# A change to a kernel

A Trainium2 kernel in Tile. Each change is traced through the code before it is run; then its result is given, and at the end why.

## The inputs

From the reference program:

~~~python
D_MODEL = 1024
BATCH = 1
SEQ = 512
DEPTH = 2
CHUNK = 64
QBLOCK = 128
N_A = DEPTH // 2
N_B = DEPTH - N_A
FOX_HEADS = 16
FOX_HEAD_DIM = 64
FOX_WIDTH = FOX_HEADS * FOX_HEAD_DIM
MLA_HEADS = 16
MLA_NOPE = 128
MLA_ROPE = 64
MLA_V = 128
KV_LORA = 256
Q_LORA = 768
ROPE_THETA = 10000.0
D_FF = 2816
CONV_W = 3
EPS = 1e-6
kernel_name = 'hybrid_fox_mla_yoco_convffn'
_drawn_inputs = setup_inputs
def setup_inputs(seed: int = 0) -> dict:
    key = jax.random.key(seed)
    ks = jax.random.split(key, 24)
    f32 = jnp.float32
    res = (2.0 * DEPTH) ** -0.5
    def nrm(k, shape, scale):
        return jax.random.normal(k, shape, f32) * scale
    def gain(k, shape):
        return 1.0 + 0.02 * jax.random.normal(k, shape, f32)
    w_fox_in = jnp.concatenate([
        nrm(ks[2], (N_A, D_MODEL, 3 * FOX_WIDTH), D_MODEL ** -0.5),
        nrm(ks[3], (N_A, D_MODEL, FOX_HEADS), 0.1 * D_MODEL ** -0.5)], axis=-1)
    return {
        'x': jax.random.normal(ks[0], (BATCH, SEQ, D_MODEL), f32),
        'fox_norm': gain(ks[1], (N_A, D_MODEL)),
        'w_fox_in': w_fox_in,
        'b_fox_f': jax.random.uniform(ks[4], (N_A, FOX_HEADS), f32, 1.0, 6.0),
        'w_fox_out': nrm(ks[5], (N_A, FOX_WIDTH, D_MODEL), FOX_WIDTH ** -0.5 * res),
        'kv_in_norm': gain(ks[6], (D_MODEL,)),
        'w_dkv': nrm(ks[7], (D_MODEL, KV_LORA + MLA_ROPE), D_MODEL ** -0.5),
        'kv_norm': gain(ks[8], (KV_LORA,)),
        'w_uk': nrm(ks[9], (KV_LORA, MLA_HEADS * MLA_NOPE), KV_LORA ** -0.5),
        'w_uv': nrm(ks[10], (KV_LORA, MLA_HEADS * MLA_V), KV_LORA ** -0.5),
        'mla_norm': gain(ks[11], (N_B, D_MODEL)),
        'w_dq': nrm(ks[12], (N_B, D_MODEL, Q_LORA), D_MODEL ** -0.5),
        'q_norm': gain(ks[13], (N_B, Q_LORA)),
        'w_uq': nrm(ks[14], (N_B, Q_LORA, MLA_HEADS * (MLA_NOPE + MLA_ROPE)), Q_LORA ** -0.5),
        'w_mla_out': nrm(ks[15], (N_B, MLA_HEADS * MLA_V, D_MODEL), (MLA_HEADS * MLA_V) ** -0.5 * res),
        'ffn_norm': gain(ks[16], (DEPTH, D_MODEL)),
        'w_ffn_in': nrm(ks[17], (DEPTH, D_MODEL, 2 * D_FF), D_MODEL ** -0.5),
        'ffn_conv_w': nrm(ks[18], (DEPTH, CONV_W, 2 * D_FF), CONV_W ** -0.5),
        'ffn_conv_b': nrm(ks[19], (DEPTH, 2 * D_FF), 0.01),
        'w_ffn_out': nrm(ks[20], (DEPTH, D_FF, D_MODEL), D_FF ** -0.5 * res),
        'final_norm': gain(ks[21], (D_MODEL,)),
    }
def setup_inputs(seed=0):
    import zlib
    import numpy as np
    out = dict(_drawn_inputs(seed))
    spreads = {}
    factors = {'fox_norm': 8.0,
     'kv_in_norm': 8.0,
     'kv_norm': 8.0,
     'mla_norm': 8.0,
     'q_norm': 8.0,
     'ffn_norm': 4.981,
     'ffn_conv_b': 8.0,
     'final_norm': 2.744}
    for name, (base, spread) in spreads.items():
        noise = np.random.default_rng([zlib.crc32(name.encode()), seed]).standard_normal(out[name].shape)
        drawn = base * np.exp(spread * noise) if base else spread * noise
        out[name] = __import__('jax').numpy.asarray(drawn.astype(out[name].dtype))
    for name, factor in factors.items():
        out[name] = (out[name] * factor).astype(out[name].dtype)
    return out
~~~

## The kernel

This version passes the check below.

~~~python
from contextlib import ExitStack
import concourse.bass as bass
import concourse.tile as tile
from concourse import mybir
from concourse._compat import with_exitstack
F32 = mybir.dt.float32
F32R = mybir.dt.float32r
AF = mybir.ActivationFunctionType
ALU = mybir.AluOpType
AX = mybir.AxisListType
PSUM = bass.MemoryType.PSUM
DRAM = bass.MemoryType.DRAM
P = 128
S = 512
NT = S // P
D = 1024
KD = D // P
DEPTH = 2
FH, FD = 16, 64
MH, MN, MR, MV = 16, 128, 64, 128
KVL, QL = 256, 768
KQ = QL // P
KL = KVL // P
DFF = 2816
KF = DFF // P
EPS = 1e-6
NEG = -1e38
BIG = 3e38
FSCALE = FD ** -0.5
MSCALE = (MN + MR) ** -0.5
G_FOX, G_FFN, G_KVIN, G_MLA, G_KV, G_Q, G_FIN, G_N = 0, 8, 24, 32, 40, 42, 48, 56
C_ID, C_MF, C_MM, C_COS, C_SIN, C_U, C_N = 0, 128, 640, 1152, 1664, 2176, 2688
VCH = (0, 384, 768, 1040)
FOX_FILL = {12: (4, (0,) * 4), 13: ((0, 0, 1, 1), (1,) * 4), 14: ((0, 1, 2, 2), (2,) * 4), 15: ((2,), (3,) * 7)}
MLA_FILL = {13: ((), ((0, 6),)), 14: (((0, 6),), ((0, 2), (1, 1))), 15: (((0, 1), (1, 2)), ((1, 5),))}
FIN_POOL = (6, 7)
ROPE_POOL = (0,)
@with_exitstack
def tile_kernel(ctx, tc, xT_d, gains_d, bf_d, const_d, conv_d, wv_d, wq_d, wk_d, wfo_d,
                wdq_d, wdkv_d, wuqn_d, wuqr_d, wuk_d, wuv_d, wmo_d, wfi_d, wfu_d, out_d):
    nc = tc.nc
    v, a, g, pe = nc.vector, nc.scalar, nc.gpsimd, nc.tensor
    cp = ctx.enter_context(tc.tile_pool(name="cp", bufs=1))
    wp = ctx.enter_context(tc.tile_pool(name="wp", bufs=2))
    bp = ctx.enter_context(tc.tile_pool(name="bp", bufs=3))
    ps = ctx.enter_context(tc.tile_pool(name="ps", bufs=3, space=PSUM))
    dp = ctx.enter_context(tc.tile_pool(name="dp", bufs=1, space=DRAM))
    cnt = [0]
    def T(pool, shape, dt, tag, bufs=None):
        cnt[0] += 1
        kw = {} if bufs is None else {"bufs": bufs}
        return pool.tile(shape, dt, tag=tag, name=f"{tag}_{cnt[0]}", **kw)
    def acc():
        return T(ps, [P, 512], F32, "acc", 3)
    def att():
        return T(ps, [P, 512], F32, "att", 5)
    def r2():
        return T(cp, [P, 512], F32, "r2", 3)
    def big(k, name):
        return T(bp, [P, 8, 2, S], F32R, "big", 3)[:, :k]
    def f(ap):
        return ap.bitcast(F32)
    def mm3(out, w, x, start, stop):
        (wh, wl), (xh, xl) = w, x
        pe.matmul(out, wh, xh, start=start, stop=False)
        pe.matmul(out, wh, xl, start=False, stop=False)
        pe.matmul(out, wl, xh, start=False, stop=stop)
    def load_w(src, shape, gain=None, eng=None, into=None):
        n = 1
        for s in shape[1:]:
            n *= s
        raw = T(wp, [P, 1024], F32, "raw", 3)[:, :n]
        nc.sync.dma_start(raw, src)
        if gain is not None:
            k, c = gain
            r3 = raw.rearrange("p (k c) -> p k c", c=n // k)
            g.tensor_tensor(out=r3, in0=r3, in1=c.unsqueeze(2).to_broadcast([P, k, n // k]), op=ALU.mult)
        if into is None:
            into = T(wp, [P, 1024], F32R, "whi", 2), T(wp, [P, 1024], F32R, "wlo", 2)
        hi, lo = (t[:, :n] for t in into)
        a.copy(hi, raw)
        (eng or v).tensor_tensor(out=lo, in0=raw, in1=f(hi), op=ALU.subtract)
        names = " ".join(f"d{i}" for i in range(len(shape) - 1))
        kw = {f"d{i}": shape[i + 1] for i in range(len(shape) - 1)}
        pat = f"p ({names}) -> p {names}"
        return hi.rearrange(pat, **kw), lo.rearrange(pat, **kw)
    gains = cp.tile([P, G_N], F32, name="gains")
    nc.scalar.dma_start(gains, gains_d)
    def gain(base, k):
        return gains[:, base + k:base + k + 1]
    xT = cp.tile([P, KD, S], F32, name="xT")
    idf = cp.tile([P, P], F32, name="idf")
    nc.gpsimd.dma_start(idf, const_d[:, C_ID:C_ID + P])
    bfb = cp.tile([P, FH], F32, name="bfb")
    nc.gpsimd.dma_start(bfb, bf_d)
    ones = cp.tile([P, P], F32, name="ones")
    v.memset(ones, 1.0)
    ones_r = cp.tile([P, P], F32R, name="ones_r")
    v.tensor_copy(ones_r, ones)
    mhalf = cp.tile([P, NT], F32, name="mhalf")
    v.memset(mhalf, -0.5)
    warm = cp.tile([P, 2], F32, name="warm")
    a.activation(warm, ones[:, 0:2], AF.Ln)
    class Squares:
        def __init__(self):
            self.sum = None
        def add(self, x_ap, eng):
            sq = r2()
            if eng is a:
                a.activation(sq, x_ap, AF.Square)
            else:
                eng.tensor_tensor(out=sq, in0=x_ap, in1=x_ap, op=ALU.mult)
            if self.sum is None:
                self.sum = sq
            else:
                g.tensor_tensor(out=self.sum, in0=self.sum, in1=sq, op=ALU.add)
    def rstd_of(parts_, n, tiles=range(NT), pt=None):
        pt = att() if pt is None else pt
        m = len(tiles)
        for j, t_ in enumerate(parts_):
            for c, i in enumerate(tiles):
                pe.matmul(pt[:, 2 * c:2 * c + 2], t_[:, i * P:(i + 1) * P], ones[:, 0:2], start=(j + c == 0),
                          stop=(j == len(parts_) - 1 and c == m - 1))
        r = T(cp, [P, NT], F32, "rstd", 3)[:, :m]
        v.tensor_scalar(out=r, in0=pt[:, 0:2 * m].rearrange("p (t two) -> p t two", two=2)[:, :, 0],
                        scalar1=1.0 / n, scalar2=EPS, op0=ALU.mult, op1=ALU.add)
        g.tensor_tensor(out=r, in0=r, in1=mhalf[:, :m], op=ALU.pow)
        return r
    def bcast_ps(r, m=NT):
        rh = T(cp, [P, NT], F32R, "rh", 2)[:, :m]
        rl = T(cp, [P, NT], F32, "rl", 2)[:, :m]
        v.tensor_copy(rh, r)
        v.tensor_tensor(out=rl, in0=r, in1=f(rh), op=ALU.subtract)
        pt = att()[:, :m * P]
        for j, part in enumerate((f(rh), rl)):
            d = T(cp, [P, 512], F32R, "r2", 3)[:, :m * P]
            for i in range(m):
                v.tensor_scalar(out=d[:, i * P:(i + 1) * P], in0=idf, scalar1=part[:, i:i + 1], scalar2=None, op0=ALU.mult)
            pe.matmul(pt, ones_r, d, start=(j == 0), stop=(j == 1))
        return pt
    def bcast(r, R=None):
        pt = bcast_ps(r)
        if R is None:
            R = T(cp, [P, S], F32, "R", 1)
        a.copy(R, pt)
        return R
    def split_x(dst, k, src, gn):
        if gn is None:
            a.copy(dst[:, k, 0, :], src)
            v.tensor_tensor(out=dst[:, k, 1, :], in0=src, in1=f(dst[:, k, 0, :]), op=ALU.subtract)
        else:
            a.activation(dst[:, k, 0, :], src, AF.Copy, scale=gn)
            v.scalar_tensor_tensor(out=dst[:, k, 1, :], in0=src, scalar=gn, in1=f(dst[:, k, 0, :]),
                                   op0=ALU.mult, op1=ALU.subtract)
    def parts(t, k, sl=slice(None)):
        return t[:, k, 0, sl], t[:, k, 1, sl]
    def attn_scores(p_pool, passes, mask):
        nm = T(p_pool, [P, NT], F32, "nm", 2)
        l = T(p_pool, [P, NT], F32, "l", 2)
        es = []
        for i in range(NT):
            n = (i + 1) * P
            s_ps = att()
            mms = passes(i, n)
            for j, (lt, rt) in enumerate(mms):
                pe.matmul(s_ps[:, :n], lt, rt, start=(j == 0), stop=(j == len(mms) - 1))
            e = T(p_pool, [P, n], F32, f"e{i}", 2)
            v.tensor_tensor_reduce(out=e, in0=s_ps[:, :n], in1=mask[:, S - n:], scale=-1.0, scalar=BIG,
                                   op0=ALU.add, op1=ALU.min, accum_out=nm[:, i:i + 1])
            a.activation(e, e, AF.Exp, scale=-1.0, bias=nm[:, i:i + 1], accum_out=l[:, i:i + 1])
            es.append(e)
        rl = T(p_pool, [P, NT], F32, "rl", 2)
        v.reciprocal(rl, l)
        for i in range(NT):
            v.tensor_scalar(out=es[i], in0=es[i], scalar1=rl[:, i:i + 1], scalar2=None, op0=ALU.mult)
        return es
    def attn_pT(p_pool, es):
        out = []
        for j in range(NT):
            w = S - j * P
            pt = att()
            for i in range(j, NT):
                pe.transpose(out=pt[:, (i - j) * P:(i - j + 1) * P], in_=es[i][:, j * P:(j + 1) * P], identity=idf)
            hi = T(p_pool, [P, w], F32R, f"pth{j}", 1)
            lo = T(p_pool, [P, w], F32R, f"ptl{j}", 1)
            a.copy(hi, pt[:, :w])
            v.tensor_tensor(out=lo, in0=pt[:, :w], in1=f(hi), op=ALU.subtract)
            out.append((hi, lo))
        return out
    def out_tile(pt, loads, nk, src):
        k = 0
        for load, kn in loads:
            wh, wl = load()
            for kk in range(kn):
                mm3(pt, (wh[:, kk, :], wl[:, kk, :]), src(k), k == 0, k == nk - 1)
                k += 1
                yield
    def out_proj(tile_of, gbase):
        xs = big(KD, "xs")
        squares = Squares()
        for d in range(KD):
            pt, steps = tile_of(d)
            for _ in steps:
                pass
            v.tensor_tensor(out=xT[:, d, :], in0=pt, in1=xT[:, d, :], op=ALU.add)
            split_x(xs, d, xT[:, d, :], None if gbase is None else gain(gbase, d))
            squares.add(xT[:, d, :], a if d == KD - 1 else g)
        return xs, squares
    class Rstd:
        def __init__(self, squares):
            self.squares, self.step, self.R, self.todo = squares, 0, None, []
        def after(self, evacuate):
            if self.R is None:
                self.todo.append(evacuate)
                if self.step == 0:
                    self.r = rstd_of([self.squares.sum], D)
                else:
                    self.R = bcast(self.r)
                    for e in self.todo:
                        e(self.R)
                self.step += 1
            else:
                evacuate(self.R)
    def ffn(layer, xs, squares, gbase):
        with tc.tile_pool(name=f"ffn{layer}", bufs=1, reuse_waits="tile") as fp:
            conv = T(fp, [P, KF, 2, 4], F32, "conv", 1)
            nc.gpsimd.dma_start(conv, conv_d[layer])
            act = [big(8, "act0"), big(8, "act1"), T(fp, [P, KF - 16, 2, S], F32R, "act2", 1)]
            rstd = Rstd(squares)
            cs = {}
            def evacuate(j, b, pt, R):
                u = T(fp, [P, S], F32, "u", 3)
                v.tensor_tensor(out=u, in0=pt, in1=R, op=ALU.mult)
                cw = conv[:, j, b, :]
                c = cs[b] = T(fp, [P, S], F32, f"c{b}", 2)
                a.activation(c, u, AF.Identity, scale=cw[:, 2:3], bias=cw[:, 3:4])
                for s in (1, 2):
                    v.scalar_tensor_tensor(out=c[:, s:], in0=u[:, :S - s], scalar=cw[:, 2 - s:3 - s],
                                           in1=c[:, s:], op0=ALU.mult, op1=ALU.add)
                if b == 1:
                    sg = T(fp, [P, S], F32, "sg", 2)
                    a.activation(sg, cs[0], AF.Silu)
                    v.tensor_tensor(out=sg, in0=sg, in1=cs[1], op=ALU.mult)
                    split_x(act[j // 8], j % 8, sg, None)
            for j in range(KF):
                for b in range(2):
                    wh, wl = load_w(wfi_d[layer, j, b], [P, KD, P])
                    pt = acc()
                    for k in range(KD):
                        mm3(pt, (wh[:, k, :], wl[:, k, :]), parts(xs, k), k == 0, k == KD - 1)
                    rstd.after(lambda R, j=j, b=b, pt=pt: evacuate(j, b, pt, R))
            chunks = ((0, 8), (8, 8), (16, 6))
            def load(d, c):
                k0, kn = chunks[c]
                return load_w(wfu_d[layer, d, :, k0 * P:(k0 + kn) * P], [P, kn, P])
            def src(k):
                return parts(act[k // 8], k % 8)
            def tile_of(d):
                pt = acc()
                return pt, out_tile(pt, [(lambda c=c: load(d, c), chunks[c][1]) for c in range(3)], KF, src)
            if layer < DEPTH - 1:
                return out_proj(tile_of, gbase)
            squares = Squares()
            for d in range(KD - 1):
                pt, steps = tile_of(d)
                for _ in steps:
                    pass
                v.tensor_tensor(out=xT[:, d, :], in0=pt, in1=xT[:, d, :], op=ALU.add)
                squares.add(xT[:, d, :], g)
            d, H = KD - 1, S // 2
            pts = [acc()[:, :H] for _ in range(2)]
            tail = r2()
            def half(c, w, h, k0=0, k1=8):
                for kk in range(k0, min(k1, chunks[c][1])):
                    k = chunks[c][0] + kk
                    xh, xl = src(k)
                    sl = slice(h * H, (h + 1) * H)
                    mm3(pts[h], (w[0][:, kk, :], w[1][:, kk, :]), (xh[:, sl], xl[:, sl]), k == 0, k == KF - 1)
            def add(h):
                sl = slice(h * H, (h + 1) * H)
                v.tensor_tensor(out=xT[:, d, sl], in0=pts[h], in1=xT[:, d, sl], op=ALU.add)
                a.activation(tail[:, sl], xT[:, d, sl], AF.Square)
            def factors(h):
                return rstd_of([squares.sum, tail], D, tiles=range(h * NT // 2, (h + 1) * NT // 2))
            def spread(r):
                R = bcast_ps(r, NT // 2)
                Rs = r2()[:, :H]
                a.copy(Rs, R)
                return R, Rs
            def finish(h, R, Rs):
                sl = slice(h * H, (h + 1) * H)
                for i in range(0, KD, 2):
                    o = T(fp, [P, 2, H], F32, "o", 6)
                    for e in range(2):
                        if i + e in FIN_POOL:
                            g.tensor_tensor(out=o[:, e, :], in0=xT[:, i + e, sl], in1=Rs, op=ALU.mult)
                            a.activation(o[:, e, :], o[:, e, :], AF.Copy, scale=gain(G_FIN, i + e))
                        else:
                            v.scalar_tensor_tensor(out=o[:, e, :], in0=xT[:, i + e, sl], scalar=gain(G_FIN, i + e),
                                                   in1=R, op0=ALU.mult, op1=ALU.mult)
                    nc.sync.dma_start(out_d[i:i + 2, :, sl].rearrange("d p t -> p d t"), o)
            w = load(d, 0)
            half(0, w, 0)
            half(0, w, 1)
            ws = [load(d, c) for c in (1, 2)]
            half(1, ws[0], 0)
            half(2, ws[1], 0)
            add(0)
            half(1, ws[0], 1, 0, 4)
            r = factors(0)
            half(1, ws[0], 1, 4, 8)
            half(2, ws[1], 1, 0, 1)
            R = spread(r)
            half(2, ws[1], 1, 1, 6)
            add(1)
            r = factors(1)
            finish(0, *R)
            finish(1, *spread(r))
    with tc.tile_pool(name="fx", bufs=1, reuse_waits="tile") as fp:
        mask = T(fp, [P, S], F32, "mask", 1)
        xraw = big(KD, "xraw")
        V = T(bp, [P, NT, FH, 2 * FD], F32R, "big", 3)
        squares = Squares()
        def load_v(c, kp):
            if c == 2:
                nc.sync.dma_start(xT[:, 2 * kp, :], xT_d[2 * kp])
            w = load_w(wv_d[c][kp], [P, 2, VCH[c + 1] - VCH[c]])
            if c == 2:
                nc.sync.dma_start(xT[:, 2 * kp + 1, :], xT_d[2 * kp + 1])
            return w
        def mm_v(c, kp, w, pts):
            n = VCH[c + 1] - VCH[c]
            for kk in range(2):
                k = 2 * kp + kk
                if c == 2:
                    split_x(xraw, k, xT[:, k, :], gain(G_FOX, k))
                    squares.add(xT[:, k, :], v if k % 2 else a)
                for t in range(NT):
                    xh, xl = parts(xraw, k, slice(t * P, (t + 1) * P))
                    o = pts[t][:, :n]
                    pe.matmul(o, xh, w[0][:, kk, :], start=(k == 0), stop=False)
                    pe.matmul(o, xh, w[1][:, kk, :], start=False, stop=False)
                    pe.matmul(o, xl, w[0][:, kk, :], start=False, stop=(k == KD - 1))
        def split_v(c, pts, rs):
            h0, h1 = VCH[c] // FD, min(VCH[c + 1], D) // FD
            for t in range(NT):
                vs = pts[t][:, :(h1 - h0) * FD].rearrange("p (h d) -> p h d", d=FD)
                vh = V[:, t, h0:h1, 0:FD]
                a.activation(vh, vs, AF.Copy, scale=rs[:, t:t + 1])
                v.scalar_tensor_tensor(out=V[:, t, h0:h1, FD:2 * FD], in0=vs, scalar=rs[:, t:t + 1], in1=f(vh),
                                       op0=ALU.mult, op1=ALU.subtract)
        def forget(pts, rs):
            z = T(fp, [P, NT, FH], F32, "z", 1)
            zn = T(fp, [P, NT, FH], F32, "zn", 1)
            for t in range(NT):
                v.scalar_tensor_tensor(out=z[:, t, :], in0=pts[t][:, D - VCH[2]:VCH[3] - VCH[2]],
                                       scalar=rs[:, t:t + 1], in1=bfb, op0=ALU.mult, op1=ALU.add)
            v.tensor_scalar(out=zn, in0=z, scalar1=-1.0, scalar2=None, op0=ALU.mult)
            v.tensor_tensor(out=zn, in0=z, in1=zn, op=ALU.max)
            a.activation(zn, zn, AF.Exp, scale=-1.0)
            a.activation(zn, zn, AF.Ln, bias=1.0)
            v.tensor_scalar(out=z, in0=z, scalar1=0.0, scalar2=None, op0=ALU.min)
            v.tensor_tensor(out=z, in0=z, in1=zn, op=ALU.subtract)
            return z
        cum_d = dp.tile([2, FH, 4, S], F32R, name="cum_d")
        def cumulate(z):
            cps = att()
            for t in range(NT):
                pe.matmul(cps[0:FH, t * P:S], z[:, t, :], U[:, 0:S - t * P], start=(t == 0), stop=(t == NT - 1))
            chi = T(fp, [P, S], F32R, "ptl0", 1)[0:FH]
            clo = T(fp, [P, S], F32R, "m1", 2)[0:FH]
            a.copy(chi, cps[0:FH, :])
            v.tensor_tensor(out=clo, in0=cps[0:FH, :], in1=f(chi), op=ALU.subtract)
            for r, src in ((0, chi), (1, clo)):
                nc.gpsimd.dma_start(cum_d[0, :, r, :], src)
                neg = T(fp, [P, S], F32R, "m2", 2)[0:FH]
                v.tensor_scalar(out=neg, in0=f(src), scalar1=-1.0, scalar2=None, op0=ALU.mult)
                nc.gpsimd.dma_start(cum_d[1, :, 2 + r, :], neg)
        def normalise(ks):
            for k in ks:
                t_ = r2()
                v.tensor_tensor(out=t_, in0=xT[:, k, :], in1=R, op=ALU.mult)
                split_x(xn, k, t_, gain(G_FOX, k))
        steps = [(c, kp) for c in (2, 0, 1) for kp in range(KD // 2)]
        w = load_v(*steps[0])
        U = T(fp, [P, S], F32, "e3", 2)
        nc.gpsimd.dma_start(U, const_d[:, C_U:C_U + S])
        nc.gpsimd.dma_start(mask, const_d[:, C_MF:C_MF + S])
        cst = T(fp, [P, S], F32R, "pth0", 1)[0:FH]
        v.memset(cst.bitcast(F32), 1.0)
        for r in (2, 3):
            nc.gpsimd.dma_start(cum_d[0, :, r, :], cst)
            nc.gpsimd.dma_start(cum_d[1, :, r - 2, :], cst)
        for i, (c, kp) in enumerate(steps):
            if kp == 0:
                pts = [acc() if t < (1 if c == 0 else 2) else att() for t in range(NT)]
            w_next = load_v(*steps[i + 1]) if i + 1 < len(steps) else None
            mm_v(c, kp, w, pts)
            w = w_next
            if (c, kp) == (2, 3):
                pts2 = pts
            elif (c, kp) == (0, 0):
                rs = rstd_of([squares.sum], D, pt=pts2[3][:, 504:512])
                split_v(2, pts2, rs)
                z = forget(pts2, rs)
            elif (c, kp) == (0, 1):
                R = bcast(rs)
                xn = big(KD, "xn")
            elif (c, kp) == (0, 2):
                cumulate(z)
            elif (c, kp) == (0, 3):
                split_v(0, pts, rs)
            elif c == 1:
                normalise((2 * kp, 2 * kp + 1))
        split_v(1, pts, rs)
        oT = big(KD, "oT")
        qs, ks = {}, {}
        def proj_q(j):
            wh, wl = load_w(wq_d[j], [P, KD, P], eng=g)
            pt = acc()
            for k in range(KD):
                mm3(pt, (wh[:, k, :], wl[:, k, :]), parts(xn, k), k == 0, k == KD - 1)
                if k < KD - 1:
                    yield
            for e in range(2):
                t1 = T(fp, [P, S], F32R, "t1", 4)
                t2 = T(fp, [P, S], F32R, "t2", 4)
                nc.gpsimd.dma_start(t2[64:68], cum_d[0, 2 * j + e])
                src = pt[64 * e:64 * e + 64, :]
                a.activation(t1[0:64], src, AF.Copy, scale=FSCALE)
                v.scalar_tensor_tensor(out=t1[64:128], in0=src, scalar=FSCALE, in1=f(t1[0:64]),
                                       op0=ALU.mult, op1=ALU.subtract)
                a.copy(t2[0:64], f(t1[0:64]))
                qs[2 * j + e] = t1, t2
            yield
        def proj_k(j):
            wh, wl = load_w(wk_d[j], [P, KD, P], eng=g)
            pt = acc()
            for k in range(KD):
                mm3(pt, (wh[:, k, :], wl[:, k, :]), parts(xn, k), k == 0, k == KD - 1)
                if k < KD - 1:
                    yield
            for e in range(2):
                m1 = T(fp, [P, S], F32R, "m1", 2)
                m2 = T(fp, [P, S], F32R, "m2", 2)
                nc.gpsimd.dma_start(m2[64:68], cum_d[1, 2 * j + e])
                src = pt[64 * e:64 * e + 64, :]
                a.copy(m1[0:64], src)
                v.tensor_tensor(out=m2[0:64], in0=src, in1=f(m1[0:64]), op=ALU.subtract)
                a.copy(m1[64:128], f(m1[0:64]))
                ks[2 * j + e] = m1, m2
            yield
        def scores(h):
            (t1, t2), (m1, m2) = qs.pop(h), ks.pop(h)
            def passes(i, n):
                sl = slice(i * P, (i + 1) * P)
                return [(t1[:, sl], m1[:, :n]), (t2[0:68, sl], m2[0:68, :n])]
            return attn_scores(fp, passes, mask)
        def values(h, pT, op_t):
            e = h % 2
            po = acc()
            for i in range(2):
                for j in range(NT):
                    pe.matmul(po[:, j * P:S], V[:, j, h, :], pT[j][i], start=(i + j == 0), stop=(i == 1 and j == NT - 1))
            tmp = r2()
            a.copy(tmp[0:64], po[64:128, :])
            v.tensor_tensor(out=op_t[64 * e:64 * e + 64, :], in0=po[0:64, :], in1=tmp[0:64], op=ALU.add)
        def wo_tile(d, pt, early):
            def load(c):
                tags = (("m1", 2), ("m2", 2)) if d == 4 else (("t1", 4), ("t2", 4))
                into = [T(fp, [P, S], F32R, t, n) for t, n in tags]
                return load_w(wfo_d[d, :, c * S:(c + 1) * S], [P, KD // 2, P], eng=g, into=into)
            loads = [(lambda c=c: load(c), KD // 2) for c in (0, 1)] if early else [(lambda: load_w(wfo_d[d], [P, KD, P]), KD)]
            return pt, out_tile(pt, loads, KD, lambda k: parts(oT, k))
        def fillers():
            for j in range(1, FH // 2):
                yield from proj_q(j)
                yield from proj_k(j)
        for u in (proj_q(0), proj_k(0)):
            for _ in u:
                pass
        es = {0: scores(0)}
        stream, ahead = fillers(), {}
        def fill(what):
            if isinstance(what, int):
                for _ in range(what):
                    next(stream)
            else:
                for d in what:
                    if d not in ahead:
                        ahead[d] = wo_tile(d, acc() if d < 2 else att(), d >= 2)
                    next(ahead[d][1])
        fill(12)
        for h in range(FH):
            if h + 1 < FH:
                es[h + 1] = scores(h + 1)
            fill(FOX_FILL.get(h, (4, 4))[0])
            pT = attn_pT(fp, es.pop(h))
            fill(FOX_FILL.get(h, (4, 4))[1])
            if h % 2 == 0:
                op_t = r2()
            values(h, pT, op_t)
            if h % 2:
                split_x(oT, h // 2, op_t, None)
        fill((4,) * 7)
        xs, squares = out_proj(lambda d: ahead[d] if d in ahead else wo_tile(d, acc(), False), G_FFN)
    xs, squares = ffn(0, xs, squares, None)
    with tc.tile_pool(name="ml", bufs=1, reuse_waits="tile") as mp:
        cosT = T(mp, [P, S], F32, "cosT", 1)
        sinT = T(mp, [P, S], F32, "sinT", 1)
        nc.gpsimd.dma_start(cosT, const_d[:, C_COS:C_COS + S])
        nc.gpsimd.dma_start(sinT, const_d[:, C_SIN:C_SIN + S])
        qc = T(bp, [P, KQ + KL, S], F32, "big", 3)
        rstd = Rstd(squares)
        def down(w_d, gbase, dst):
            wh, wl = load_w(w_d, [P, KD, P], gain=(KD, gains[:, gbase:gbase + KD]))
            pt = acc()
            for k in range(KD):
                mm3(pt, (wh[:, k, :], wl[:, k, :]), parts(xs, k), k == 0, k == KD - 1)
            rstd.after(lambda R: v.tensor_tensor(out=dst, in0=pt, in1=R, op=ALU.mult))
        def latents(base, nk, Rl, gbase):
            for k in range(nk):
                t_ = r2()
                v.tensor_tensor(out=t_, in0=qc[:, base + k, :], in1=Rl, op=ALU.mult)
                split_x(lat, base + k, t_, gain(gbase, k))
        def rope(A):
            c, t_ = r2(), r2()
            g.tensor_tensor(out=c, in0=A, in1=cosT, op=ALU.mult)
            for i in range(4):
                o, x = slice(32 * i, 32 * i + 32), slice(32 * (i ^ 1), 32 * (i ^ 1) + 32)
                (g if i in ROPE_POOL else v).tensor_tensor(out=t_[o], in0=A[x], in1=sinT[x], op=ALU.mult)
            v.tensor_tensor(out=A, in0=c, in1=t_, op=ALU.add)
        def split_ps(dst, pt, sc):
            a.activation(dst[:, 0, :], pt, AF.Copy, scale=sc)
            v.scalar_tensor_tensor(out=dst[:, 1, :], in0=pt, scalar=sc, in1=f(dst[:, 0, :]),
                                   op0=ALU.mult, op1=ALU.subtract)
        rot, tns, kns, Vs = {}, {}, {}, {}
        def mm_lat(w, k0, n):
            pt = acc()
            for k in range(n):
                mm3(pt, (w[0][:, k, :], w[1][:, k, :]), parts(lat, k0 + k), k == 0, k == n - 1)
            return pt
        def mm_rope(j):
            return mm_lat(load_w(wuqr_d[j], [P, KQ, P], eng=g), 0, KQ)
        def turn(pt):
            A = r2()
            a.activation(A, pt, AF.Copy, scale=MSCALE)
            rope(A)
            return A
        def split_rot(j, A):
            tr = T(mp, [P, 2, S], F32R, "tr", 1)
            for e in range(2):
                sl, ot = slice(64 * e, 64 * e + 64), slice(64 - 64 * e, 128 - 64 * e)
                a.copy(tr[sl, e, :], A[sl])
                v.tensor_tensor(out=tr[ot, e, :], in0=A[sl], in1=f(tr[sl, e, :]), op=ALU.subtract)
            rot[j] = tr
        def proj_q(h):
            pt = mm_lat(load_w(wuqn_d[h], [P, KQ, P], eng=g), 0, KQ)
            tns[h] = T(mp, [P, 2, S], F32R, "tn", 2)
            split_ps(tns[h], pt, MSCALE)
        def proj_k(h):
            pt = mm_lat(load_w(wuk_d[h], [P, KL, P], eng=g), KQ, KL)
            kns[h] = T(mp, [P, 2, S], F32R, "kn", 2)
            split_ps(kns[h], pt, 1.0)
        def proj_v(j):
            wh, wl = load_w(wuv_d[j], [P, KL, 2 * MV], eng=g)
            Vp = T(mp, [P, NT, 2, 2 * MV], F32R, "Vp", 1)
            for t in range(NT):
                o = acc()[:, :2 * MV]
                for k in range(KL):
                    xh, xl = parts(lat, KQ + k, slice(t * P, (t + 1) * P))
                    pe.matmul(o, xh, wh[:, k, :], start=(k == 0), stop=False)
                    pe.matmul(o, xh, wl[:, k, :], start=False, stop=False)
                    pe.matmul(o, xl, wh[:, k, :], start=False, stop=(k == KL - 1))
                a.copy(Vp[:, t, 0, :], o)
                v.tensor_tensor(out=Vp[:, t, 1, :], in0=o, in1=f(Vp[:, t, 0, :]), op=ALU.subtract)
            Vs[j] = Vp
        def mscores(h):
            tr, tn, kn, e = rot[h // 2], tns.pop(h), kns.pop(h), h % 2
            def passes(i, n):
                sl = slice(i * P, (i + 1) * P)
                return [(tn[:, 0, sl], kn[:, 0, :n]), (tn[:, 0, sl], kn[:, 1, :n]), (tn[:, 1, sl], kn[:, 0, :n]),
                        (tr[:, e, sl], mr[:, 0, :n]), (tr[:, e, sl], mr[:, 1, :n])]
            return attn_scores(mp, passes, mask)
        def mvalues(h, pT):
            e, Vp = h % 2, Vs[h // 2]
            po = acc()
            for i, c in ((0, 0), (0, 1), (1, 0)):
                for j in range(NT):
                    pe.matmul(po[:, j * P:S], Vp[:, j, c, e * MV:(e + 1) * MV], pT[j][i], start=(i + j + c == 0),
                              stop=(i == 1 and j == NT - 1))
            split_ps(oTs[h // 8][:, h % 8], po, 1.0)
        squares = Squares()
        for j in range(KQ):
            down(wdq_d[j], G_MLA, qc[:, j, :])
            if j:
                for i in ((0, 1) if j == 1 else (j,)):
                    squares.add(qc[:, i, :], a if i == KQ - 1 else g)
        lat = big(KQ + KL, "lat")
        down(wdkv_d[0], G_KVIN, qc[:, KQ, :])
        r = rstd_of([squares.sum], QL)
        down(wdkv_d[1], G_KVIN, qc[:, KQ + 1, :])
        latents(0, KQ, bcast(r, T(mp, [P, S], F32, "e3", 2)), G_Q)
        krt = r2()
        down(wdkv_d[KL], G_KVIN, krt)
        mask = T(cp, [P, S], F32, "R", 1)
        nc.gpsimd.dma_start(mask, const_d[:, C_MM:C_MM + S])
        squares = Squares()
        for k in range(KL):
            squares.add(qc[:, KQ + k, :], a if k else v)
        pt = mm_rope(0)
        proj_q(0)
        r = rstd_of([squares.sum], KVL)
        rope(krt)
        mr = T(mp, [P, 2, S], F32R, "mr", 1)
        a.copy(mr[:, 0, :], krt)
        v.tensor_tensor(out=mr[:, 1, :], in0=krt, in1=f(mr[:, 0, :]), op=ALU.subtract)
        proj_q(1)
        latents(KQ, KL, bcast(r, T(mp, [P, S], F32, "e3", 2)), G_KV)
        split_rot(0, turn(pt))
        proj_k(0)
        oTs = [big(8, "oT0"), big(8, "oT1")]
        def mo_tile(d, pt):
            return pt, out_tile(pt, [(lambda c=c: load_w(wmo_d[d, :, c * D:(c + 1) * D], [P, 8, P]), 8) for c in (0, 1)],
                                MH, lambda k: parts(oTs[k // 8], k % 8))
        ahead = {}
        def fill(d, n):
            if d not in ahead:
                ahead[d] = mo_tile(d, acc() if d == 0 else att())
            for _ in range(n):
                next(ahead[d][1])
        es = {0: mscores(0)}
        proj_k(1)
        proj_k(2)
        proj_q(2)
        for h in range(MH):
            more = h + 2 < MH
            if h + 1 < MH:
                es[h + 1] = mscores(h + 1)
            if h % 2 == 0:
                if more:
                    pt = mm_rope(h // 2 + 1)
                proj_v(h // 2)
                if more:
                    A = turn(pt)
            elif more:
                proj_q(h + 2)
            fill_mla = MLA_FILL.get(h, ((), ()))
            for d, n in fill_mla[0]:
                fill(d, n)
            pT = attn_pT(mp, es.pop(h))
            if more and h % 2 == 0:
                split_rot(h // 2 + 1, A)
            if h + 3 < MH:
                proj_k(h + 3)
                if h % 2:
                    proj_q(h + 3)
            for d, n in fill_mla[1]:
                fill(d, n)
            mvalues(h, pT)
        xs, squares = out_proj(lambda d: ahead[d] if d in ahead else mo_tile(d, acc()), G_FFN + KD)
    ffn(1, xs, squares, None)
def _constants():
    import numpy as np
    c = np.zeros((P, C_N), np.float32)
    i, j = np.arange(P)[:, None], np.arange(P)[None, :]
    c[:, C_ID:C_ID + P] = i == j
    c[:, C_MF + S - P:C_MF + S] = np.where(j <= i, 0.0, NEG)
    c[:, C_MM + S - 64:C_MM + S] = np.where(i < 64, NEG, 0.0)
    pos = np.arange(S, dtype=np.float32)
    inv = (np.float32(10000.0) ** (-np.arange(0, MR, 2, dtype=np.float32) / np.float32(MR))).astype(np.float32)
    ang = (inv[:, None] * pos[None, :]).astype(np.float32)
    cos, sin = np.cos(ang.astype(np.float64)), np.sin(ang.astype(np.float64))
    c[:, C_COS:C_COS + S] = np.concatenate([cos] * 4)
    c[:, C_SIN:C_SIN + S] = np.concatenate([sin, -sin] * 2)
    c[:, C_U:C_U + S] = i <= np.arange(S)[None, :]
    return c
def _layout(a):
    import numpy as np
    a = {k: np.asarray(x) for k, x in a.items()}
    def cols(w, c0, n):
        k = w.shape[0] // P
        return np.ascontiguousarray(w[:, c0:c0 + n].reshape(k, P, n).transpose(1, 0, 2)).reshape(P, k * n)
    def tiles(w, n=P):
        return np.stack([cols(w, c, n) for c in range(0, w.shape[1], n)])
    def vec(x):
        return x.reshape(-1, P).T
    o = {}
    o["xT"] = np.ascontiguousarray(a["x"][0].T).reshape(KD, P, S)
    o["gains"] = np.concatenate([vec(a["fox_norm"][0]), vec(a["ffn_norm"]), vec(a["kv_in_norm"]), vec(a["mla_norm"][0]),
                                 vec(a["kv_norm"]), vec(a["q_norm"][0]), vec(a["final_norm"])], axis=1)
    o["bf"] = np.broadcast_to(a["b_fox_f"], (P, FH))
    o["const"] = _constants()
    cw = np.concatenate([a["ffn_conv_w"], a["ffn_conv_b"][:, None]], axis=1)
    o["conv"] = cw.reshape(DEPTH, 4, 2, KF, P).transpose(0, 4, 3, 2, 1)
    w = a["w_fox_in"][0]
    wv = w[:, 2 * D:]
    for c in range(3):
        n = VCH[c + 1] - VCH[c]
        o[f"wv{c}"] = np.stack([cols(wv[2 * P * k:2 * P * (k + 1)], VCH[c], n) for k in range(KD // 2)])
    o["wq"] = tiles(w[:, :D])
    o["wk"] = tiles(w[:, D:2 * D])
    o["wfo"] = tiles(a["w_fox_out"][0])
    o["wdq"] = tiles(a["w_dq"][0])
    wd = a["w_dkv"]
    o["wdkv"] = tiles(np.concatenate([wd, wd[:, KVL:]], axis=1))
    uq = a["w_uq"][0].reshape(QL, MH, MN + MR)
    o["wuqn"] = tiles(uq[:, :, :MN].reshape(QL, MH * MN))
    o["wuqr"] = tiles(uq[:, :, MN:].reshape(QL, MH * MR))
    o["wuk"] = tiles(a["w_uk"])
    o["wuv"] = tiles(a["w_uv"], 2 * MV)
    o["wmo"] = tiles(a["w_mla_out"][0])
    o["wfi"] = np.stack([np.stack([tiles(x[:, :DFF]), tiles(x[:, DFF:])], axis=1) for x in a["w_ffn_in"]])
    o["wfu"] = np.stack([tiles(x) for x in a["w_ffn_out"]])
    return {k: np.ascontiguousarray(x, dtype=np.float32) for k, x in o.items()}
_ORDER = ["xT", "gains", "bf", "const", "conv", "wv", "wq", "wk", "wfo", "wdq", "wdkv", "wuqn", "wuqr", "wuk", "wuv", "wmo",
          "wfi", "wfu"]
def kernel(**inputs):
    import numpy as np
    import concourse.bacc as bacc
    from concourse.bass_utils import run_bass_kernel_spmd
    arrays = _layout(inputs)
    nc = bacc.Bacc("TRN2", target_bir_lowering=False, num_devices=1)
    aps = {}
    for name, x in arrays.items():
        aps[name] = nc.dram_tensor(f"in_{name}", x.shape, F32, kind="ExternalInput").ap()
    aps["wv"] = [aps[f"wv{c}"] for c in range(3)]
    out = nc.dram_tensor("out_xT", (KD, P, S), F32, kind="ExternalOutput").ap()
    with tile.TileContext(nc) as tc:
        tile_kernel(tc, *[aps[n] for n in _ORDER], out)
    r = run_bass_kernel_spmd(nc, [{f"in_{n}": x for n, x in arrays.items()}], core_ids=[0])
    got = r.results[0]["out_xT"]
    return np.ascontiguousarray(got.reshape(D, S).T)[None]
~~~

## The check

Each version is built for the chip and then run in the instruction-level simulator with its race detector on. The run must end, and the outputs must be finite and agree with the reference within bounds. A version can fail by a data race, a semaphore race, a deadlock, NaN or inf, wrong values, a read of memory that it has not written, or a refusal by the build. The simulator fills memory that was never written with NaN and refuses most reads of bytes that still belong to an earlier tile. Tile gives a tile its slot at its first write; tiles of one tag take their slots in the order in which the code first writes them, while other ready work may be reordered; a deadlock over slots is found when the kernel is built.

## Change 1, to the kernel above

~~~diff
--- before.py
+++ after.py
@@ -30,6 +30,7 @@
 MSCALE = (MN + MR) ** -0.5
 G_FOX, G_FFN, G_KVIN, G_MLA, G_KV, G_Q, G_FIN, G_N = 0, 8, 24, 32, 40, 42, 48, 56
 C_ID, C_MF, C_MM, C_COS, C_SIN, C_U, C_N = 0, 128, 640, 1152, 1664, 2176, 2688
+R2 = 4
 VCH = (0, 384, 768, 1040)
 FOX_FILL = {12: (4, (0,) * 4), 13: ((0, 0, 1, 1), (1,) * 4), 14: ((0, 1, 2, 2), (2,) * 4), 15: ((2,), (3,) * 7)}
 MLA_FILL = {13: ((), ((0, 6),)), 14: (((0, 6),), ((0, 2), (1, 1))), 15: (((0, 1), (1, 2)), ((1, 5),))}
@@ -55,7 +56,7 @@
     def att():
         return T(ps, [P, 512], F32, "att", 5)
     def r2():
-        return T(cp, [P, 512], F32, "r2", 3)
+        return T(cp, [P, 512], F32, "r2", R2)
     def big(k, name):
         return T(bp, [P, 8, 2, S], F32R, "big", 3)[:, :k]
     def f(ap):
@@ -93,18 +94,18 @@
     nc.gpsimd.dma_start(idf, const_d[:, C_ID:C_ID + P])
     bfb = cp.tile([P, FH], F32, name="bfb")
     nc.gpsimd.dma_start(bfb, bf_d)
-    ones = cp.tile([P, P], F32, name="ones")
+    ones = cp.tile([P, 2], F32, name="ones")
     v.memset(ones, 1.0)
     ones_r = cp.tile([P, P], F32R, name="ones_r")
-    v.tensor_copy(ones_r, ones)
+    v.memset(f(ones_r), 1.0)
     mhalf = cp.tile([P, NT], F32, name="mhalf")
     v.memset(mhalf, -0.5)
     warm = cp.tile([P, 2], F32, name="warm")
-    a.activation(warm, ones[:, 0:2], AF.Ln)
+    a.activation(warm, ones, AF.Ln)
     class Squares:
         def __init__(self):
             self.sum = None
-        def add(self, x_ap, eng):
+        def add(self, x_ap, eng, adder=None):
             sq = r2()
             if eng is a:
                 a.activation(sq, x_ap, AF.Square)
@@ -113,13 +114,13 @@
             if self.sum is None:
                 self.sum = sq
             else:
-                g.tensor_tensor(out=self.sum, in0=self.sum, in1=sq, op=ALU.add)
+                (adder or g).tensor_tensor(out=self.sum, in0=self.sum, in1=sq, op=ALU.add)
     def rstd_of(parts_, n, tiles=range(NT), pt=None):
         pt = att() if pt is None else pt
         m = len(tiles)
         for j, t_ in enumerate(parts_):
             for c, i in enumerate(tiles):
-                pe.matmul(pt[:, 2 * c:2 * c + 2], t_[:, i * P:(i + 1) * P], ones[:, 0:2], start=(j + c == 0),
+                pe.matmul(pt[:, 2 * c:2 * c + 2], t_[:, i * P:(i + 1) * P], ones, start=(j + c == 0),
                           stop=(j == len(parts_) - 1 and c == m - 1))
         r = T(cp, [P, NT], F32, "rstd", 3)[:, :m]
         v.tensor_scalar(out=r, in0=pt[:, 0:2 * m].rearrange("p (t two) -> p t two", two=2)[:, :, 0],
@@ -133,7 +134,7 @@
         v.tensor_tensor(out=rl, in0=r, in1=f(rh), op=ALU.subtract)
         pt = att()[:, :m * P]
         for j, part in enumerate((f(rh), rl)):
-            d = T(cp, [P, 512], F32R, "r2", 3)[:, :m * P]
+            d = T(cp, [P, 512], F32R, "r2", R2)[:, :m * P]
             for i in range(m):
                 v.tensor_scalar(out=d[:, i * P:(i + 1) * P], in0=idf, scalar1=part[:, i:i + 1], scalar2=None, op0=ALU.mult)
             pe.matmul(pt, ones_r, d, start=(j == 0), stop=(j == 1))
@@ -600,24 +601,25 @@
         down(wdkv_d[0], G_KVIN, qc[:, KQ, :])
         r = rstd_of([squares.sum], QL)
         down(wdkv_d[1], G_KVIN, qc[:, KQ + 1, :])
-        latents(0, KQ, bcast(r, T(mp, [P, S], F32, "e3", 2)), G_Q)
+        Rq = bcast(r, T(mp, [P, S], F32, "e3", 2))
+        squares = Squares()
+        for k in range(KL):
+            squares.add(qc[:, KQ + k, :], a, v)
+        latents(0, KQ, Rq, G_Q)
         krt = r2()
         down(wdkv_d[KL], G_KVIN, krt)
+        r = rstd_of([squares.sum], KVL)
         mask = T(cp, [P, S], F32, "R", 1)
         nc.gpsimd.dma_start(mask, const_d[:, C_MM:C_MM + S])
-        squares = Squares()
-        for k in range(KL):
-            squares.add(qc[:, KQ + k, :], a if k else v)
         pt = mm_rope(0)
+        latents(KQ, KL, bcast(r, T(mp, [P, S], F32, "e3", 2)), G_KV)
         proj_q(0)
-        r = rstd_of([squares.sum], KVL)
+        split_rot(0, turn(pt))
+        proj_q(1)
         rope(krt)
         mr = T(mp, [P, 2, S], F32R, "mr", 1)
         a.copy(mr[:, 0, :], krt)
         v.tensor_tensor(out=mr[:, 1, :], in0=krt, in1=f(mr[:, 0, :]), op=ALU.subtract)
-        proj_q(1)
-        latents(KQ, KL, bcast(r, T(mp, [P, S], F32, "e3", 2)), G_KV)
-        split_rot(0, turn(pt))
         proj_k(0)
         oTs = [big(8, "oT0"), big(8, "oT1")]
         def mo_tile(d, pt):
~~~

### Trace

1. The hunks in order.
 - `R2 = 4` is added and sets the bufs of tag `r2` in `r2()` and, later in the diff, in `bcast_ps`. This is one more 2048-byte slot per partition.
 - `ones` shrinks from [P,128] to [P,2]. `ones_r` is filled by `v.memset(f(ones_r), 1.0)`. `warm` and `rstd_of` read `ones` whole.
 - `Squares.add` gets an `adder`, with g as the default.
 - In the MLA block the KV squares move before `latents(0, ...)`, use a for the square and v for the add. Their `rstd_of` moves after the krt projection. The KV latents, `split_rot(0, turn(pt))`, `proj_q(1)` and `rope(krt)` are reordered.

2. Space in `cp`, in bytes per partition with 32-byte padding: gains 224, xT 16384, idf 512, bfb 64, ones 32, ones_r 512, mhalf 32, warm 32, r2 4×2048 = 8192, rstd 96, rh 64, rl 64, R 2048. The total is 28256. `wp` holds raw 12288 + whi 8192 + wlo 8192 = 28672. `bp` holds 3×32768 = 98304. Together these come to 155232.

3. Each inner pool is added in turn.
 - `fx`: mask 2048, z and zn 512, pth and ptl 10240, m1 and m2 8192, e0..e3 10240, t1 and t2 16384, nm/l/rl 192. The total is 47808.
 - `ffn`: conv 704, act2 24576, u 6144, c0 and c1 8192, sg 4096, o 12288. The total is 56000, and the sum is 211232.
 - `ml`: cosT and sinT 4096, tr 4096, tn 8192, kn 8192, Vp 8192, mr 4096, e 10240, pth and ptl 10240, nm/l/rl 192. The total is 57536, and the sum is 212768.

 The Trainium skill's SBUF page gives 224 KiB less 16 KiB of descriptor scratch, about 208 KiB = 212992. The largest sum leaves 224 bytes. With the old 512-byte `ones` it would be 213248, over the limit, so the shrink is what pays for the slot. Small constants that the builder places for itself are not printed, so the margin stays thin.

4. Are all readers of `ones` content with two columns? `warm` is [P,2] and reads [P,2]. `rstd_of` writes `pt[:, 2*c:2*c+2]`, two columns, with `ones` as moving operand [P,2]. No other reader of `ones` is left, because the old `tensor_copy(ones_r, ones)` is gone. The shapes agree.

5. Who writes `ones_r` before `pe.matmul(pt, ones_r, d, ...)`? The memset covers all 128 columns through a bitcast view of the same tile, so dependence tracking sees the same bytes. The value 1.0 is exact in any reduced fp32 form. One question remains: does the build demand that a float32r matmul operand come from an instruction that writes float32r? Direct producers elsewhere (`a.copy(hi, raw)`, the `lo` subtractions, the `d` tiles) do write F32R. `cst.bitcast(F32)` is memset as F32, but it reaches the PE only through F32R-typed DMAs, so it is no full precedent. The Trainium skill does not say. Nothing printed shows a refusal; this stays an open risk.

6. Adder and engine legality: `squares.add(qc[:, KQ + k, :], a, v)` squares on ScalarE from SBUF fp32, then `v.tensor_tensor` adds two SBUF tiles, both starting at partition 0. Both are legal. For k=0 the tile becomes the sum; for k=1 one add follows. Other callers pass no adder and keep g.

7. Are the squared bytes written? `down(wdkv_d[0])` and `down(wdkv_d[1])` come before. By then `rstd.R` exists: the call for wdq 0 stored an evacuation, the call for wdq 1 made R and ran both, and later calls evacuate at once. So qc slices 6 and 7 are written before the squares read them. The Q sum's `rstd_of` is also traced before `squares` is rebound, so it reads the Q sum.

8. `r2` slots. A strict rotation could make a held sum block a later tile. The unchanged `out_proj` holds a sum across seven more `sq` tiles in three slots, and the language takes slots from a free pool, so live counts decide.
 - Bcast for Rq: two `d` tiles, both released by their matmuls.
 - Squares: sum and `sqB`, with `sqB` released after the v add.
 - `latents(0, 6)`: t_ k=0 has sum + t_ = 2 live. A middle trip, k=3, reuses a slot whose split reads have finished. k=5 is the same. Three slots rotate beside the sum.
 - krt's first write: the sum and krt are held. `rstd_of([squares.sum], KVL)` then releases the sum and needs no r2 tile.
 - KV bcast: krt + two `d` = 3. KV latents: krt + up to two t_.
 - `turn(pt)`: A, c, t_ with krt = 4, exactly the four slots. c and t_ end at the add into A, and that add waits on nothing later. A ends in `split_rot(0)`.
 - `rope(krt)`: krt, c, t_ = 3, then `mr` is split and krt is freed.

 No point needs a fifth slot. With three slots the `turn` step would have held four, and R2 = 4 closes that.

9. Name `r`: `Rq = bcast(r, ...)` consumes the Q factor before `r = rstd_of(..., KVL)` rebinds it, and the second bcast gets the KV factor. `rstd` has three slots. The two `e3` tiles use two slots: Rq is last read by `latents(0, ...)`, the other by `latents(KQ, ...)`. Both precede the first `mscores`, so no cycle forms.

10. Mask on tag `R`, one slot: the previous holder is the D-norm R, last read by the krt evacuation, which is traced before the mask DMA. Rq lies in `e3`, not in `R`. The order holds.

11. PSUM: `pt = mm_rope(0)` holds one of three acc banks through the KV bcast (an att bank) and `proj_q(0)` (another acc). Then `turn` reads it on ScalarE. `down` keeps its own local `pt`, so rebinding the outer name does no harm. The 3 + 5 banks are unchanged.

12. `lat` readers: `mm_rope(0)` and `proj_q(0)` use slices 0..5, written by the first latents. `proj_k(0)` uses 6..7, written by the second. `split_rot(0)` fills both halves of each `tr[:, e, :]` before `mscores(0)`. `mr` is also written before that. `big` holds xs, qc and lat; xs ends with the krt projection and qc with the KV latents, so oT0 and oT1 find slots.

13. Forecast: values, ordering and slot lifetimes hold. The riskiest new access is the four-slot peak in `turn(pt)`, closed by `R2 = 4` and by the KV sum's release at the earlier `rstd_of`. What remains is a possible refusal by the build, either over the 224-byte space margin or over the F32 memset feeding an F32R matmul. The printed lines establish neither, so a pass is expected.

Verdict before the run: it passes the check (chance of passing: 69 in 100).

### Result

The version passed the check.

## Why change 1 passed

A near version deadlocked:

~~~text
DeadlockException: Deadlock detected!
Tile r2_1152_5845 (needed by I-5848, InstTensorTensor from kernel.py::532) is waiting for a slot of tag 'r2' of pool 'cp' (bufs=3); all of that tag's slots are held by r2_1125_5718, r2_1150_5842, r2_1151_5844.
Tile att_1199_6029 (needed by I-6030, InstMatmult from kernel.py::167) is waiting for a slot of tag 'att' of pool 'ps' (bufs=5); all of that tag's slots are held by att_1171_5916, att_1173_5925, att_1175_5934, att_1177_5943, att_1197_6020.
Tile kn_1238_6188 (needed by I-6189, InstActivation from kernel.py::535) is waiting for a slot of tag 'kn' of pool 'ml' (bufs=2); all of that tag's slots are held by kn_1184_5971, kn_1189_5987.
[cut]
~~~

From that version to this one:

~~~diff
--- before.py
+++ after.py
@@ -31,5 +31,5 @@
 G_FOX, G_FFN, G_KVIN, G_MLA, G_KV, G_Q, G_FIN, G_N = 0, 8, 24, 32, 40, 42, 48, 56
 C_ID, C_MF, C_MM, C_COS, C_SIN, C_U, C_N = 0, 128, 640, 1152, 1664, 2176, 2688
-R2 = 3
+R2 = 4
 VCH = (0, 384, 768, 1040)
 FOX_FILL = {12: (4, (0,) * 4), 13: ((0, 0, 1, 1), (1,) * 4), 14: ((0, 1, 2, 2), (2,) * 4), 15: ((2,), (3,) * 7)}
@@ -95,12 +95,12 @@
     bfb = cp.tile([P, FH], F32, name="bfb")
     nc.gpsimd.dma_start(bfb, bf_d)
-    ones = cp.tile([P, P], F32, name="ones")
+    ones = cp.tile([P, 2], F32, name="ones")
     v.memset(ones, 1.0)
     ones_r = cp.tile([P, P], F32R, name="ones_r")
-    v.tensor_copy(ones_r, ones)
+    v.memset(f(ones_r), 1.0)
     mhalf = cp.tile([P, NT], F32, name="mhalf")
     v.memset(mhalf, -0.5)
     warm = cp.tile([P, 2], F32, name="warm")
-    a.activation(warm, ones[:, 0:2], AF.Ln)
+    a.activation(warm, ones, AF.Ln)
     class Squares:
         def __init__(self):
@@ -121,5 +121,5 @@
         for j, t_ in enumerate(parts_):
             for c, i in enumerate(tiles):
-                pe.matmul(pt[:, 2 * c:2 * c + 2], t_[:, i * P:(i + 1) * P], ones[:, 0:2], start=(j + c == 0),
+                pe.matmul(pt[:, 2 * c:2 * c + 2], t_[:, i * P:(i + 1) * P], ones, start=(j + c == 0),
                           stop=(j == len(parts_) - 1 and c == m - 1))
         r = T(cp, [P, NT], F32, "rstd", 3)[:, :m]
~~~

The tightest place is `split_rot(0, turn(pt))`, which this change puts before `rope(krt)`. At that point `krt` is written and unread, so it keeps an `r2` slot. `turn` adds `A`, and `rope(A)` adds `c` and `t_`: four live tiles. `R2 = 4` gives exactly four slots. The add into `A` frees `c` and `t_`, so `rope(krt)` can then run and free `krt`.

The near version had `R2 = 3`. Its message shows `r2_1152_5845`, needed by an `InstTensorTensor`, waiting while r2_1125, r2_1150 and r2_1151 hold all slots. These are very likely `t_`, then `krt`, `A` and `c`. `krt` ends only after `rope(krt)`, whose own `r2` tiles are first written later in the tag's order, so nothing frees a slot. The `att` and `kn` lines are likely later work held up behind it. In the earlier kernel `rope(krt)` and the `mr` split came before `turn(pt)`, so `krt` was gone and three slots sufficed.

The deciding rule, tag slots in order of first write, is in the task's statement of the check. The fourth slot costs 2048 bytes; the shrink of `ones` to [P,2] returns 480. The largest sum is then 212768 against about 212992 on the Trainium skill's SBUF page. A build with `R2 = 4` and the full `ones` was not run.

On a chip. No chip run of this version is shown, and a pass in the simulator leaves that open.

The trace in hindsight. The forecast was right. Step 8 decided it: it counted krt, A, c and t_ as "exactly the four slots" and said three slots would have had to hold four, which the near version's message bears out. The recounted totals agree: 28256, 155232, 47808, 56000, 57536 and 212768. The pass settles two doubts left open for the build: the 224-byte margin was enough, and the F32 memset of `f(ones_r)` feeding the matmul was accepted. Step 5 rested on a builder rule that is not printed, and step 3 on unseen builder constants; both said so.

To carry over. When a reordering moves the last reader of a held tile behind a helper that takes several tiles of the same tag, count the live tiles at the helper's peak, the held one included, against that tag's bufs, and then add the extra slot's bytes to the fullest pool sum.
